# A change to a kernel

A Trainium2 kernel in raw Bass. Each change is traced through the code before it is run; then its result is given, and at the end why.

## The inputs

From the reference program:

~~~python
D_MODEL = 1024
BATCH = 1
SEQ = 512
DEPTH = 1
HEAD_DIM = 64
NORM_EPS = 1e-6
RWKV_HEADS = 8
RWKV_WIDTH = RWKV_HEADS * HEAD_DIM
LORA_DECAY = 64
LORA_AAA = 64
LORA_GATE = 128
RWKV_COLS = 3 * RWKV_WIDTH + LORA_DECAY + LORA_AAA + LORA_GATE
RWKV_SPLITS = (RWKV_WIDTH, 2 * RWKV_WIDTH, 3 * RWKV_WIDTH,
               3 * RWKV_WIDTH + LORA_DECAY, 3 * RWKV_WIDTH + LORA_DECAY + LORA_AAA)
RWKV_GN_EPS = 64e-5
CONV_WIDTH = 512
CONV_K = 3
CONV_COLS = 3 * CONV_WIDTH
ATTN_GROUPS = ((128, 1), (512, 4), (2048, 16))
HEADS_PER_GROUP = 4
ATTN_HEADS = HEADS_PER_GROUP * len(ATTN_GROUPS)
ATTN_WIDTH = ATTN_HEADS * HEAD_DIM
ATTN_COLS = 3 * ATTN_WIDTH
ATTN_OUT_WIDTH = HEADS_PER_GROUP * HEAD_DIM
ALIBI_MAX_EXP = 8.0
N_BRANCH = 3
GATE_COLS = N_BRANCH * D_MODEL
IN_COLS = RWKV_COLS + CONV_COLS + ATTN_COLS + GATE_COLS
IN_SPLITS = (RWKV_COLS, RWKV_COLS + CONV_COLS, RWKV_COLS + CONV_COLS + ATTN_COLS)
D_FF = ((8 * D_MODEL + 767) // 768) * 256
~~~

The reference program's inputs, by name, type and shape:

~~~text
x: float32 [1, 512, 1024]
norm_mix_pre: float32 [1, 1024]
norm_mix_post: float32 [1, 1024]
norm_ffn_pre: float32 [1, 1024]
norm_ffn_post: float32 [1, 1024]
w_in: float32 [1, 1024, 8704]
rwkv_mu: float32 [1, 1792]
rwkv_w0: float32 [1, 512]
rwkv_w_up: float32 [1, 64, 512]
rwkv_a0: float32 [1, 512]
rwkv_a_up: float32 [1, 64, 512]
rwkv_g_up: float32 [1, 128, 512]
rwkv_k_k: float32 [1, 512]
rwkv_k_a: float32 [1, 512]
rwkv_r_k: float32 [1, 8, 64]
rwkv_ln_w: float32 [1, 512]
rwkv_ln_b: float32 [1, 512]
conv_w: float32 [1, 3, 512]
w_branch: float32 [1, 1280, 1024]
w_out: float32 [1, 1024, 1024]
w_ffn_in: float32 [1, 1024, 5632]
w_ffn_out: float32 [1, 2816, 1024]
~~~

## The kernel

This version passes the check below. Parts that the changes do not touch are left out, as marked.

~~~python
import math
from contextlib import ExitStack
import concourse.bass as bass
from concourse import mybir
def hybrid_layer(nc, x, norm_mix_pre, norm_mix_post, norm_ffn_pre, norm_ffn_post, w_in, rwkv_mu,
                 rwkv_w0, rwkv_w_up, rwkv_a0, rwkv_a_up, rwkv_g_up, rwkv_k_k, rwkv_k_a, rwkv_r_k,
                 rwkv_ln_w, rwkv_ln_b, conv_w, w_branch, w_out, w_ffn_in, w_ffn_out, out, spill):
    F = mybir.dt.float32
    R = mybir.dt.float32r
    I32 = mybir.dt.int32
    ALU = mybir.AluOpType
    ACT = mybir.ActivationFunctionType
    AX = mybir.AxisListType.X
    P = 128
    SEQ, D = x.shape[1], x.shape[2]
    NT = SEQ // P
    KT = D // P
    HD = 64
    NH = rwkv_r_k.shape[1]
    RW = NH * HD
    NJ = RW // P
    CW = conv_w.shape[2]
    CJ = CW // P
# ... lines 24 to 28 left out
    FT = w_ffn_out.shape[1] // P
# ... lines 30 to 36 left out
    BT = 2 * NJ + 2
    NORM_EPS, GN_EPS = 1e-6, 64e-5
    DECAY = math.exp(-0.5)
    NEG = -3.0e38
    PAD = 2
    PITCH = SEQ + PAD
    LEVELS = 6
    SC = 256
# ... lines 45 to 50 left out
    N_MERGE, N_OUT, N_FIN, N_FOUT = D // SC, KT // 2, FT, FT // 2
    S_ATT = N_WIN
    S_MERGE = S_ATT + 1
    S_OUT = S_MERGE + N_MERGE
    S_FIN = S_OUT + N_OUT
    S_FOUT = S_FIN + N_FIN
    N_SLOTS = S_FOUT + N_FOUT
# ... lines 58 to 63 left out
    C_CONV = C_RK + NJ
    C_PRE = C_CONV + 3 * CJ
# ... lines 66 to 71 stand in the diff
            return (4 * math.prod(shape[1:]) + 31) // 32 * 32
        def fixed(name, shape, dt=F):
# ... lines 74 to 79 left out
        a_hi = fixed("a_hi", [P, KT, SEQ], R)
        a_lo = fixed("a_lo", [P, KT, SEQ], R)
        ident = fixed("ident", [P, P])
        causal = fixed("causal", [P, 2, P])
        chunk_run = fixed("chunk_run", [P, SEQ])
        head_rows = nc.alloc_sbuf_tensor_at("head_rows", [P, 2 * P], F, offset=top[0])
# ... lines 86 to 89 left out
        params = fixed("params", [P, 68])
        stat = fixed("stat", [P, 64])
        small = fixed("small", [P, 128])
        ARENA = top[0]
        def arena(name, shape, offset, dt=F):
            assert ARENA + offset + size(shape) <= nc.sbuf_usable_end, (name, offset)
            return nc.alloc_sbuf_tensor_at(name, shape, dt, offset=ARENA + offset), offset + size(shape)
# ... lines 97 to 103 stand in the diff
        AT_Q = up32(ATT_T * PITCH * 4)
        y_c, AT_TAIL = arena("y_c", [P, 2, SEQ], AT_YC)
        param_rows, _ = arena("param_rows", [64, P], AT_TAIL + 5 * 4 * SEQ + 4096)
        PITCH4 = 4 * PITCH
        qk_sorted, o = arena("qk_sorted", [P, 2, 4, SEQ], AT_C)
        assert o <= AT_Q
# ... lines 110 to 132 left out
        wt, _ = arena("wt", [P, NH, P], o)
        cum, o = arena("cum", [P, NJ, P], e)
        tt, _ = arena("tt", [P, NH, P], e)
# ... lines 136 to 138 left out
        qb, _ = arena("qb", [P, NH, HD], o)
        sq, o = arena("sq", [P, NJ, P], e)
        xs, _ = arena("xs", [P, NH, HD], e)
        k2, e = arena("k2", [P, NJ, P], o)
        us, _ = arena("us", [P, NH, HD], o)
# ... lines 144 to 148 left out
        assert o <= AT_YC, (o, AT_YC)
# ... lines 150 to 153 left out
        y1, o = arena("y1", [P, NH, HD], o)
        y2, o = arena("y2", [P, NH, HD], o)
        ln_wb, o = arena("ln_wb", [P, 2, RW], o)
        y_a, o = arena("y_a", [P, NJ, SEQ], o)
        merged, o = arena("merged", [P, KT, SEQ], 0)
        gain_mix, o = arena("gain_mix", [P, D], max(o, up32(3 * CJ * PITCH * 4)))
        assert o <= AT_C
        y_hi, o = arena("y_hi", [P, BT, SEQ], AT_C, R)
        y_lo, o = arena("y_lo", [P, BT, SEQ], o, R)
        g_att, o = arena("g_att", [P, KT, SEQ], o)
        g_ab, o = arena("g_ab", [P, 2, 2, 2, SEQ], o)
        tmp, o = arena("tmp", [P, 2, SEQ], o)
        x_in, _ = arena("x_in", [P, NT, D], AT_C)
        f_hi, o = arena("f_hi", [P, FT, SEQ], 0, R)
        f_lo, o = arena("f_lo", [P, FT, SEQ], o, R)
        x1, o = arena("x1", [P, NT, D], o)
        gain_ffn, o = arena("gain_ffn", [P, D], o)
        f_sig, e = arena("f_sig", [P, SEQ], o)
        f_act, e = arena("f_act", [P, SEQ], e)
        squares, _ = arena("squares", [P, D], o)
        row, e = arena("row", [P, D], e)
        h2_tok, o = arena("h2_tok", [P, NT, D], 0)
        h2_f32, o = arena("h2_f32", [P, KT, SEQ], o)
        ps = ctx.enter_context(nc.psum_tensor("ps", [P, 8, SEQ], F))
        class Signal:
            def __init__(self, name, per=1):
                self.sem, self.per = ctx.enter_context(nc.semaphore(name)), per
            def at(self, turn=0, k=0):
                return turn * self.per + k + 1
        def sem(name):
            return ctx.enter_context(nc.semaphore(name))
        raw_loaded = [sem("raw_loaded_even"), sem("raw_loaded_odd")]
        hi_ready, lo_ready, slot_used = sem("hi_ready"), sem("lo_ready"), sem("slot_used")
        x_loaded, rows_loaded, ups_loaded = [sem("x_loaded_0"), sem("x_loaded_1")], sem("rows_loaded"), sem("ups_loaded")
# ... lines 188 to 192 left out
        xin_loaded, gains_loaded, out_stored = sem("xin_loaded"), sem("gains_loaded"), sem("out_stored")
# ... lines 194 to 200 stand in the diff
        scores_done, scores_max, probs_ready = sem("scores_done"), sem("scores_max"), sem("probs_ready")
# ... lines 202 to 218 left out
        y_std, y_ready, y_turned, y_a_ready = Signal("y_std"), Signal("y_ready"), Signal("y_turned"), Signal("y_a_ready")
# ... lines 220 to 226 stand in the diff
        block = ctx.enter_context(nc.Block())
        def cols(j0, n=1, lo=PAD, width=SEQ):
            return proj[:, j0:j0 + n, lo:lo + width]
        def q_row(gi, hh, which):
            rows, j = slice(HD * (hh % 2), HD * (hh % 2) + HD), hh // 2
            if gi == 0:
                return proj[rows, ATT_T + which * AJ + j, PAD:PAD + SEQ]
# ... lines 234 to 242 left out
        def over(ap, shape):
            return ap.unsqueeze(2).broadcast_to(shape)
# ... lines 245 to 247 left out
        def blocks(gi):
# ... lines 249 to 254 stand in the diff
        class Chain:
            def __init__(self, eng, s):
                self.eng, self.sem, self.base, self.k, self.per, self.turn = eng, s, 0, 0, 0, 0
            def link(self, ins):
                self.k += 1
                ins.then_inc(self.sem, 1)
                self.eng.wait_ge(self.sem, self.turn * self.per + self.base + self.k)
            def loop(self, per):
                self.base, self.k, self.per = self.base + self.k, 0, per
            def begin(self, turn):
                self.turn, self.k = turn, 0
            def end(self, turns):
                assert self.k == self.per, (self.k, self.per)
# ... lines 268 to 274 left out
        def _(sp):
# ... lines 276 to 280 left out
            def load(n, parts):
                b = par(n)
                if not (isinstance(n, int) and n < 2):
                    sp.wait_ge(lo_ready, n - 1)
                for dst, src in parts:
                    sp.dma_start(dst, src).then_inc(raw_loaded[b], 16)
# ... lines 287 to 290 left out
            sp.dma_start(x_tok[:, 0:2], x[0].rearrange("(t p) d -> p t d", p=P)[:, 0:2]).then_inc(x_loaded[0], 16)
            par.b = 0
            load(0, [(half8(0), wi[0])])
            sp.dma_start(x_tok[:, 2:4], x[0].rearrange("(t p) d -> p t d", p=P)[:, 2:4]).then_inc(x_loaded[1], 16)
# ... lines 295 to 302 left out
            sp.wait_ge(xm_ready.sem, NT)
            for b in range(2):
                sp.wait_ge(spilled[b], 16 * (3 * CJ // 4))
            sp.dma_start(cols(CONV_T, 3 * CJ), sd[:, SPILL_CONV:SPILL_CONV + 3 * CJ]).then_inc(conv_loaded, 16)
            par.b = (S_REST + 1) % 2
            load(S_REST + 1, [(half8(par.b), wi[S_REST + 1])])
            sp.wait_ge(y_a_ready.sem, NT)
            for b in range(2):
                sp.wait_ge(spilled[b], 16 * (NT * PER_T // 2))
            sp.dma_start(cols(ATT_T, 3 * AJ), sd[:, SPILL_ATT:SPILL_ATT + 3 * AJ]).then_inc(qkv_loaded, 16)
# ... lines 313 to 316 left out
            load(S_ATT, [(half2(par.b), wb[:, 2 * NJ:BT, :])])
            for g in range(N_MERGE):
                par.b = (S_MERGE + g) % 2
                load(S_MERGE + g, [(half8(par.b), wb[:, 0:2 * NJ, g * SC:(g + 1) * SC])])
                if g == 0:
                    for b in range(2):
                        sp.wait_ge(spilled[b], SPILLED[b])
                    sp.wait_ge(y_lo_ready, BT)
                    sp.wait_ge(y_hi_ready, BT)
                    gate = [sd[:, SPILL_GATE + br * KT:SPILL_GATE + (br + 1) * KT] for br in range(3)]
                    sp.dma_start(g_att[:], gate[2]).then_inc(g_att_loaded, 16)
                if g >= 2:
                    sp.wait_ge(pair_merged, g - 1)
                for br in range(2):
                    sp.dma_start(g_ab[:, g % 2, br], gate[br][:, 2 * g:2 * g + 2]).then_inc(g_ab_loaded[g % 2], 16)
                if g == 0:
                    sp.dma_start(gain_mix[:], norm_mix_post.broadcast_to((P, D))).then_inc(gains_loaded, 16)
            for m in range(N_OUT):
                par.b = (S_OUT + m) % 2
                load(S_OUT + m, [(half2(par.b), wo[m])])
            sp.wait_ge(slot_used, S_OUT)
            sp.wait_ge(pair_merged, N_MERGE)
            sp.dma_start(x_in[:], x[0].rearrange("(t p) d -> p t d", p=P)).then_inc(xin_loaded, 16)
            sp.dma_start(gain_ffn[:], norm_ffn_post.broadcast_to((P, D))).then_inc(gain_ffn_loaded, 16)
            wf2 = w_ffn_in[0].rearrange("(k p) (half n two c) -> n two half p k c", p=P, c=P, half=2, two=2)
            with sp.Fori(0, N_FIN // 2, 1) as i:
                for b in range(2):
                    par.b = (S_FIN + b) % 2
                    dst = w_raw[:, par.b].rearrange("p (k half c) -> p k half c", k=KT, half=2)
                    load(i * 2 + (S_FIN + b), [(dst[:, :, 0], wf2[i, b, 0]), (dst[:, :, 1], wf2[i, b, 1])])
# ... lines 347 to 349 left out
            sp.wait_ge(out_stored, 16 * NT)
        def raw_value(n, i=None, stride=2):
            extra = sum(1 for m in range(S_FIN, min(n + 1, S_FOUT)) if m % 2 == n % 2)
            value = 16 * (n // 2 + 1 + extra)
            if i is None:
                return value
            return i * (stride // 2 * (32 if n >= S_FIN else 16)) + value
        @block.gpsimd
        def _(pool):
# ... lines 359 to 388 left out
            def low(n, b):
                pool.wait_ge(hi_ready, n + 1)
                g.tensor_tensor(w_lo[:, b], w_raw[:, b], w_hi[:, b].bitcast(F), ALU.subtract).then_inc(lo_ready, 1)
# ... lines 392 to 395 left out
            g.iota(dist_i[:], [[-1, 2 * P]], base=P, channel_multiplier=1).then_inc(dist_ready, 1)
# ... lines 397 to 399 left out
            g.affine_select(out=head_rows[:], in_=head_rows[:], compare_op=ALU.is_ge, fill=0.0, base=HD - 1,
                                 pattern=[[-1, 2 * P]], channel_multiplier=HD).then_inc(dist_ready, 1)
            with pool.Fori(S_REST // 2 + 1, N_SLOTS // 2, 1) as i:
# ... lines 403 to 405 left out
        def _(act):
# ... lines 407 to 409 left out
            def high(n, loaded, b):
                act.wait_ge(raw_loaded[b], loaded)
# ... lines 412 to 420 stand in the diff
                act.dma_start(param_rows[c:c + n, :], src.rearrange("(a b) -> a b", b=P)).then_inc(rows_loaded, 16)
            act.dma_start(param_rows[C_RK:C_RK + NJ, :], rwkv_r_k[0].rearrange("(a b) c -> a (b c)", b=2)).then_inc(rows_loaded, 16)
            act.dma_start(param_rows[C_CONV:C_CONV + 3 * CJ, :],
                          conv_w[0].rearrange("k (a b) -> (k a) b", b=P)).then_inc(rows_loaded, 16)
# ... lines 425 to 448 stand in the diff
            beside = spill[0:2 * NT * PER_T].rearrange("(i k two) p s -> i k p two s", k=PER_T, two=2)
            def rwkv(T):
                def need(sig_, k=0):
                    act.wait_ge(sig_.sem, sig_.at(T, k))
                def evacuate(q):
# ... lines 454 to 459 left out
                    else:
                        act.wait_ge(slot_used, T * PER_T + (N_RWKV + k + 1))
                    s.copy(spill_buf[:, b, half], ps[:, 6 + half]).then_inc(spill_copied, 1)
# ... lines 463 to 471 left out
                s.activation(sq[:], kk[:], ACT.Square).then_inc(sq_ready.sem, 1)
# ... lines 473 to 476 left out
                s.copy(g_tok[:], ps[:, 2].rearrange("p (h c) -> p h c", h=NH)).then_inc(g_ready.sem, 1)
# ... lines 478 to 481 left out
                s.activation(cum[:], cum[:], ACT.Exp, scale=DECAY).then_inc(exps_ready.sem, 1)
                evacuate(2)
                need(ssq_ready)
                s.activation(sq[:], sq[:], ACT.Sqrt).then_inc(norm_ready.sem, 1)
# ... lines 486 to 490 left out
                s.copy(v_tok[:], ps[:, 0].rearrange("p (h c) -> p h c", h=NH)).then_inc(toks_ready.sem, 1)
                for lv in range(LEVELS):
                    need(w_done, lv)
                    s.copy(wt[:], ps[:, 3:5].rearrange("p a (h t) -> p (a h) t", t=P)).then_inc(w_ready.sem, 1)
                    if lv in (2, 4):
                        evacuate(5 + lv // 2)
                for c in range(2):
                    r = slice(HD * c, HD * c + HD)
                    need(x_done, c)
                    s.copy(xs[r], ps[r, 4].rearrange("p (h v) -> p h v", h=NH)).then_inc(x_ready.sem, 1)
                    need(u_done, c)
                    s.copy(us[r], ps[r, 1].rearrange("p (h v) -> p h v", h=NH)).then_inc(u_ready.sem, 1)
# ... lines 503 to 505 left out
                s.activation(y2[:], y1[:], ACT.Square).then_inc(y_sq.sem, 1)
                evacuate(9)
                need(y_var)
                s.activation(small[:, 48:48 + NH], small[:, 48:48 + NH], ACT.Sqrt).then_inc(y_std.sem, 1)
# ... lines 510 to 512 left out
                dst = y_a[:].rearrange("p j (t c) -> p j t c", c=P)
                s.copy(dst[:, :, T], ps[:, 0].rearrange("p (j c) -> p j c", j=NJ)).then_inc(y_a_ready.sem, 1)
# ... lines 515 to 517 left out
            def keep(m, bank):
                n, b = S_REST + m, (S_REST - N_RWKV + m) % 2
                act.wait_ge(slot_used, n + 1)
                act.wait_ge(spilled[b], 16 * ((n - N_RWKV) // 2))
                s.copy(spill_buf[:, b], ps[:, bank:bank + 2]).then_inc(spill_copied, 2)
# ... lines 523 to 533 left out
            for u in range(n_units + 1):
                if u < n_units:
                    gi, hh = ATT_UNITS[u]
                    act.wait_ge(scores_max, u + 1)
                    for t in range(NT):
# ... lines 539 to 542 left out
                        last = s.activation(p_buf[:, u % 2, c], p_buf[:, u % 2, c], ACT.Exp, bias=less_top(u)[:, t:t + 1],
                                            accum_out=sum_of(gi, t)[:, hh:hh + 1])
                    last.then_inc(probs_ready, 1)
                if u > 0:
# ... lines 547 to 550 left out
                    if ATT_UNITS[w][0] == 0:
                        s.copy(pt_buf[:, w % 2], ps[:, 4:6].rearrange("p a b -> p (a b)")[:, 0:2 * SEQ - P]).then_inc(probs_t_ready, 1)
                    else:
                        s.copy(pt_buf[:, w % 2, 0:SEQ], ps[:, 4 + w % 2]).then_inc(probs_t_ready, 1)
            act.wait_ge(mix_max, 1)
            s.activation(weights[0:HG], weights[0:HG], ACT.Exp).then_inc(mix_exp, 1)
            keep(N_LEFT - 1, 6)
            def y_part(t):
# ... lines 559 to 565 stand in the diff
                act.wait_ge(g_ab_loaded[g % 2], 32 * (g // 2 + 1))
                s.activation(g_ab[:, g % 2], g_ab[:, g % 2], ACT.Sigmoid).then_inc(g_ab_ready, 1)
# ... lines 568 to 571 left out
            for g in range(N_MERGE):
                high(S_MERGE + g + 2, raw_value(S_MERGE + g + 2), (S_MERGE + g) % 2)
                act.wait_ge(pair_merged, g + 1)
# ... lines 575 to 599 stand in the diff
                    act.wait_ge(slot_used, n + S_FIN + 1)
                    s.activation(f_sig[:], ps[:, (S_FIN + b) % 2 * 2], ACT.Sigmoid).then_inc(silu_sig, 1)
                    high(n + S_FIN + 2, raw_value(S_FIN + 2 + b, i) if not isinstance(i, int) else raw_value(S_FIN + 2 + b + 2 * i),
                         (S_FIN + b) % 2)
                    act.wait_ge(f_act_ready, n + 1)
                    dst = f_hi[:].rearrange("p (n two) t -> p n two t", two=2)
                    s.copy(dst[:, i, b], f_act[:]).then_inc(f_hi_ready, 1)
            with act.Fori(0, N_FIN // 2 - 1, 1) as i:
                ffn_in(i)
# ... lines 609 to 644 stand in the diff
                v.tensor_copy(cols(2 * n, 2), ps[:, 2 * (n % 2):2 * (n % 2) + 2]).then_inc(proj_out, 1)
            dve.wait_ge(proj_out, N_RWKV)
# ... lines 647 to 650 left out
            def rwkv(T):
# ... lines 652 to 655 left out
                def par(c, n=NJ):
                    return over(params[:, c:c + n], (P, n, P))
# ... lines 658 to 661 left out
                v.tensor_tensor(xm[:], xm[:], now, ALU.add).then_inc(xm_ready.sem, 1)
# ... lines 663 to 666 left out
                v.tensor_tensor(sig[:, 1], ps[:, 1].rearrange("p (j t) -> p j t", j=NJ), par(C_A0), ALU.add).then_inc(z_ready.sem, 1)
# ... lines 668 to 673 left out
                v.tensor_tensor(prev[:], cum[:], sig[:, 0], ALU.subtract).then_inc(sums_run.sem, 1)
# ... lines 675 to 696 left out
                for h in range(NH):
                    need(mt_done, h)
                    v.tensor_tensor(mt[:, h].rearrange("p (a b) t -> p a b t", a=2),
                                    ps[:, 1 + h % 3].rearrange("p (a b t) -> p a b t", a=2, b=2),
                                    causal[:].unsqueeze(1).broadcast_to((P, 2, 2, P)), ALU.mult).then_inc(mt_ready.sem, 1)
                need(bonus_done)
                link(v.tensor_copy(small[:, 56:56 + NH], ps[:, 5, 0:NH]))
                for lv in range(LEVELS):
                    need(q_done, lv)
                    v.tensor_tensor(qb[:], ps[:, 0].rearrange("p (h c) -> p h c", h=NH),
                                    level_mask[:, lv].unsqueeze(1).broadcast_to((P, NH, HD)), ALU.mult).then_inc(q_ready.sem, 1)
                    dst = first_half[lv](tt[:])
                    if lv == 0:
                        need(q_ready, 0)
                        add = qb[:].rearrange("p h (n b) -> p h n b", b=1)
                    else:
                        need(t_done, lv - 1)
                        need(w_done, lv - 1)
                        add = ps[:, 1].rearrange("p (h n b) -> p h n b", h=NH, b=1 << lv)
                    hn = "p h n b -> p (h n) b"
                    v.tensor_tensor(dst.rearrange(hn), dst.rearrange(hn), add.rearrange(hn), ALU.add).then_inc(t_ready.sem, 1)
                for c in range(2):
# ... lines 719 to 721 left out
                    v.tensor_tensor(st, st, over(small[:, 64 + 8 * c:72 + 8 * c], (P, NH, HD)), ALU.mult).then_inc(s_ready.sem, 1)
# ... lines 723 to 727 left out
                v.tensor_tensor(y1[:], y_ps, over(small[:, 40:40 + NH], full), ALU.subtract).then_inc(y_mid.sem, 1)
                need(y_sq)
                link(v.tensor_reduce(small[:, 48:48 + NH], y2[:], AX, ALU.add))
                v.tensor_scalar(small[:, 48:48 + NH], small[:, 48:48 + NH], 1.0 / HD, GN_EPS, ALU.mult, ALU.add).then_inc(y_var.sem, 1)
# ... lines 732 to 836 left out
            v.reciprocal(den[row4, 1], den[row4, 0]).then_inc(mix_den, 1)
            for j in range(2):
                dve.wait_ge(spread, 1 if j == 0 else 2)
                term = p_buf[:, j, 0:SEQ]
                link(v.tensor_tensor(y_c[:, j], o_win[:, j], ps[:, NG * j], ALU.mult))
                for gi in range(1, NG):
                    link(v.tensor_tensor(term, o_dil[:, gi - 1, j], ps[:, NG * j + gi], ALU.mult))
                    link(v.tensor_tensor(y_c[:, j], y_c[:, j], term, ALU.add))
# ... lines 845 to 847 left out
            last.then_inc(y_c_ready, 1)
# ... lines 849 to 856 stand in the diff
            for k in range(KT):
# ... lines 858 to 860 left out
            for g in range(N_MERGE):
                dve.wait_ge(slot_used, S_MERGE + g + 1)
                dve.wait_ge(g_ab_ready, g + 1)
                pair = merged[:, 2 * g:2 * g + 2]
                for br in range(2):
                    b0 = 4 * (g % 2) + 2 * br
                    link(v.tensor_tensor(tmp[:], ps[:, b0:b0 + 2], g_ab[:, g % 2, br], ALU.mult))
                    last = v.tensor_tensor(pair, pair, tmp[:], ALU.add)
                    if br == 0:
                        link(last)
# ... lines 871 to 892 stand in the diff
                    bank = (S_FIN + b) % 2 * 2
# ... lines 894 to 897 left out
                    lo_ = f_lo[:].rearrange("p (n two) t -> p n two t", two=2)
# ... lines 899 to 912 stand in the diff
            def three(dst, w0, w1, a0, a1, first, last):
                t_.matmul(dst, w0, a0, start=first, stop=False)
                t_.matmul(dst, w0, a1, start=False, stop=False)
                return t_.matmul(dst, w1, a0, start=False, stop=last)
            def by_channel(b, bank, ahi, alo, col_tiles=2):
                wh = w_hi[:, b].rearrange("p (k c) -> p k c", k=KT)
                wl = w_lo[:, b].rearrange("p (k c) -> p k c", k=KT)
                for m in range(col_tiles):
                    c = slice(m * P, (m + 1) * P)
                    for k in range(KT):
                        last = three(ps[:, bank + m], wh[:, k, c], wl[:, k, c], ahi[:, k], alo[:, k], k == 0, k == KT - 1)
                return last
# ... lines 925 to 951 stand in the diff
                    pe.wait_ge(lo_ready, n + 1)
                    if not isinstance(i, int):
                        pe.wait_ge(proj_out, n - 1)
                    by_channel(b, 2 * b, a_hi, a_lo).then_inc(slot_used, 1)
# ... lines 956 to 959 left out
            by_channel(n % 2, 2 * (n % 2), a_hi, a_lo).then_inc(slot_used, 1)
# ... lines 961 to 963 left out
            def rwkv(T):
# ... lines 965 to 970 left out
                def fill(count):
                    for _ in range(count):
# ... lines 973 to 984 left out
                        if kt == KT - 1:
                            last.then_inc(slot_used if half else first_tile, 1)
# ... lines 987 to 995 left out
                t_.matmul(ps[:, 2], xm[:, RT - 1], g_up[:], start=True, stop=True).then_inc(g_done.sem, 1)
                fill(2)
                need(sq_ready)
                t_.matmul(ps[:, 3], head_ones[:], sq[:].rearrange("p j t -> p (j t)"), start=True, stop=True).then_inc(ssq_done.sem, 1)
# ... lines 1000 to 1005 left out
                for h in range(NH):
# ... lines 1007 to 1013 left out
                    t_.matmul(ps[:, bank, 2 * P:4 * P], heads(kd, h), rhs, start=True, stop=True).then_inc(mt_done.sem, 1)
# ... lines 1015 to 1020 left out
                for lv in range(LEVELS):
# ... lines 1022 to 1024 left out
                    for h in range(NH):
                        src = ident[:] if lv == 0 else tt[:, h]
# ... lines 1027 to 1097 left out
            def left(m, bank):
                pe.wait_ge(lo_ready, S_REST + m + 1)
                by_channel((S_REST + m) % 2, bank, a_hi, a_lo).then_inc(slot_used, 1)
# ... lines 1101 to 1104 left out
            for t in range(AJ):
                vt = cols(ATT_T + 2 * AJ + t)[:, 0]
                for blk in range(NT):
                    src = vt[:, blk * P:(blk + 1) * P] if t < 2 else sort_tokens(vt)[:, blk]
# ... lines 1109 to 1112 left out
            def scores(u):
                gi, hh = ATT_UNITS[u]
                q, k = q_row(gi, hh, 0), q_row(gi, hh, 1)
                for n in range(NT):
                    if gi == 0:
                        k0 = max(0, n - 1)
                        dst = ps[:, 2 * (u % 2) + n // 2, (n % 2) * 2 * P + (P if n == 0 else 0):(n % 2 + 1) * 2 * P]
                    else:
                        k0 = n
                        dst = ps[:, 2 * (u % 2), n * P:(n + 1) * P]
# ... lines 1123 to 1161 left out
            def spread_rows(dst, rows, j):
                return t_.matmul(dst, head_rows[0:HG, j * P:(j + 1) * P], rows, start=True, stop=True)
# ... lines 1164 to 1170 left out
            for gi in range(NG):
                spread_rows(ps[:, NG + gi], weights[0:HG, gi], 1)
# ... lines 1173 to 1179 stand in the diff
            wl = w_lo[:, b].rearrange("p (k c) -> p k c", k=2)
            for m in range(KT):
                c = slice(m * P, (m + 1) * P)
# ... lines 1183 to 1188 stand in the diff
                wh = w_hi[:, b].rearrange("p (k c) -> p k c", k=KT)
                wl = w_lo[:, b].rearrange("p (k c) -> p k c", k=KT)
# ... lines 1191 to 1193 left out
                for br in range(2):
                    for m in range(2):
                        c = slice(m * P, (m + 1) * P)
# ... lines 1197 to 1199 left out
                                         k == 0, k == NJ - 1)
# ... lines 1201 to 1214 stand in the diff
                    pe.wait_ge(lo_ready, n + S_FIN + 1)
                    if not isinstance(i, int):
                        pe.wait_ge(f_act_ready, n - 1)
                    par = (S_FIN + b) % 2
                    by_channel(par, 2 * par, a_hi, a_lo).then_inc(slot_used, 1)
            passes(pe, ffn_in, N_FIN // 2)
            pe.wait_ge(f_lo_ready, N_FIN)
            for m in range(N_FOUT):
                pe.wait_ge(lo_ready, S_FOUT + m + 1)
                by_token((S_FOUT + m) % 2, lambda k: f_hi[:, 2 * m + k], lambda k: f_lo[:, 2 * m + k],
                         m == 0, m == N_FOUT - 1).then_inc(slot_used, 1)
_INS = ["x", "norm_mix_pre", "norm_mix_post", "norm_ffn_pre", "norm_ffn_post", "w_in", "rwkv_mu", "rwkv_w0", "rwkv_w_up",
# ... lines 1227 to 1244 left out
~~~

## The check

Each version is built for the chip and then run in the instruction-level simulator with its race detector on. The run must end, and the outputs must be finite and agree with the reference within bounds. A version can fail by a data race, a semaphore race, a deadlock, NaN or inf, wrong values, a read of memory that it has not written, or a refusal by the build. The simulator fills memory that was never written with NaN and refuses most reads of bytes that still belong to an earlier tile.

## Change 1, to the kernel above

~~~diff
--- before.py
+++ after.py
@@ -66,6 +66,7 @@
     C_FPRE = C_PRE + KT
     N_ROWS = C_FPRE + KT
     C_OMKA = 64
+    S_X, S_Z, S_EPS = 0, 16, 60
     with ExitStack() as ctx:
         top = [(nc.sbuf_base + 63) // 64 * 64]
         def size(shape):
@@ -97,7 +98,8 @@
         def up32(n):
             return (n + 31) // 32 * 32
         x_tok, o = arena("x_tok", [P, NT, D], 0)
-        h_f32, _ = arena("h_f32", [P, KT, SEQ], o)
+        h_f32, o = arena("h_f32", [P, KT, SEQ], o)
+        sq_x, o = arena("sq_x", [P, D], o)
         proj, AT_YC = arena("proj", [P, PROJ_T, PITCH], 0)
         AT_S = up32(RT * PITCH * 4)
         AT_C = up32((RT + CJ) * PITCH * 4)
@@ -194,7 +196,7 @@
         gain_ffn_loaded = sem("gain_ffn_loaded")
         dve_chain, act_chain, pool_chain = sem("dve_chain"), sem("act_chain"), sem("pool_chain")
         consts_ready, params_ready, rows_turned = sem("consts_ready"), sem("params_ready"), sem("rows_turned")
-        sums_ready, root_ready, h_ready = sem("sums_ready"), sem("root_ready"), sem("h_ready")
+        root_ready, rstd_ready, h_ready = sem("root_ready"), sem("rstd_ready"), sem("h_ready")
         turned, scaled, a_hi_ready, a_lo_ready = sem("turned"), sem("scaled"), sem("a_hi_ready"), sem("a_lo_ready")
         proj_out = sem("proj_out")
         v_turned, v_ready = sem("v_turned"), sem("v_ready")
@@ -220,7 +222,7 @@
         state_zero = sem("state_zero")
         y_hi_ready, y_lo_ready = sem("y_hi_ready"), sem("y_lo_ready")
         att_merged, pair_merged, merged_ready = sem("att_merged"), sem("pair_merged"), sem("merged_ready")
-        z_sums, z_var, z_std, x1_ready = sem("z_sums"), sem("z_var"), sem("z_std"), sem("x1_ready")
+        z_tile_done, z_root, x1_ready = sem("z_tile_done"), sem("z_root"), sem("x1_ready")
         silu_sig, f_act_ready, f_hi_ready, f_lo_ready = sem("silu_sig"), sem("f_act_ready"), sem("f_hi_ready"), sem("f_lo_ready")
         row_ready = sem("row_ready")
         SPILLED = [16 * sum(1 for n in range(N_RWKV, N_WIN) if (n - N_RWKV) % 2 == b) for b in range(2)]
@@ -249,6 +251,7 @@
             if gi == 0:
                 return [(n, k) for n in range(NT) for k in range(max(0, n - 1), n + 1)]
             return [(r, r) for r in range(NT)]
+        PART_ORDER = [*range(2 * NJ, BT), *range(2 * NJ)]
         top_of = lambda gi, t=slice(0, NT): small[:, 0:NG * NT * HG].rearrange("p (g t h) -> p g t h", g=NG, t=NT)[:, gi, t]
         sum_of = lambda gi, t=slice(0, NT): stat[:, 0:NG * NT * HG].rearrange("p (g t h) -> p g t h", g=NG, t=NT)[:, gi, t]
         less_top = lambda u: small[:, 48 + NT * (u % 2):48 + NT * (u % 2) + NT]
@@ -412,9 +415,30 @@
                 if not (isinstance(n, int) and n < 2):
                     act.wait_ge(slot_used, n - 1)
                 s.copy(w_hi[:, b], w_raw[:, b]).then_inc(hi_ready, 1)
-            def rstd_root(sums_sem, value, done, c, n, scale, eps):
-                act.wait_ge(sums_sem, value)
-                s.activation(stat[:, c:c + n], stat[:, c:c + n], ACT.Sqrt).then_inc(done, 1)
+            def root_mean_square(src, junk, c, done):
+                link(s.activation(junk, src, ACT.Square, accum_out=stat[:, c:c + 1]))
+                s.activation(stat[:, c:c + 1], stat[:, c:c + 1], ACT.Sqrt, bias=stat[:, S_EPS:S_EPS + 1],
+                             scale=1.0 / D).then_inc(done, 1)
+            def z_root_of(t, turn, slots):
+                if t < NT - 1:
+                    act.wait_ge(z_tile_done, turn * (NT - 1) + t + 1)
+                else:
+                    act.wait_ge(slot_used, slots)
+                root_mean_square(ps[:, 2 * t:2 * t + 2].rearrange("p a b -> p (a b)"), squares[:], S_Z + t, z_root)
+            def normed(turn, src, dst, f32, junk, ready, ahead):
+                lag = 1 if turn else 0
+                for i in range(NT + 2):
+                    ahead(i)
+                    j = i - lag
+                    if 0 <= j < NT:
+                        ready(j)
+                        root_mean_square(src[:, j], junk, S_X + j, root_ready)
+                        act.wait_ge(rstd_ready, turn * NT + j + 1)
+                        s.activation(dst[:, j], src[:, j], ACT.Copy, scale=stat[:, S_X + j:S_X + j + 1]).then_inc(h_ready, 1)
+                    if i >= 2:
+                        c = slice((i - 2) * P, (i - 1) * P)
+                        act.wait_ge(scaled, turn * NT + i - 1)
+                        s.copy(a_hi[:, :, c], f32[:, :, c]).then_inc(a_hi_ready, 1)
             rows = [(rwkv_mu[0], RT, C_MU), (rwkv_w0[0], NJ, C_W0), (rwkv_a0[0], NJ, C_A0), (rwkv_k_k[0], NJ, C_KK),
                     (rwkv_k_a[0], NJ, C_KA), (norm_mix_pre[0], KT, C_PRE), (norm_ffn_pre[0], KT, C_FPRE)]
             for src, n, c in rows:
@@ -425,24 +449,11 @@
             act.dma_start(lora_up[0:HD, :], rwkv_w_up[0]).then_inc(ups_loaded, 16)
             act.dma_start(lora_up[HD:P, :], rwkv_a_up[0]).then_inc(ups_loaded, 16)
             act.dma_start(g_up[:], rwkv_g_up[0]).then_inc(ups_loaded, 16)
-            for t in range(NT):
-                if t % 2 == 0:
-                    act.wait_ge(x_loaded[t // 2], 16)
-                last = s.activation(h_f32[:, 2 * t:2 * t + 2], x_tok[:, t], ACT.Square, accum_out=stat[:, t:t + 1])
-            last.then_inc(sums_ready, 1)
             act.wait_ge(params_ready, 1)
             act.dma_start(ln_wb[:, 0], rwkv_ln_w.broadcast_to((P, RW))).then_inc(ln_loaded, 16)
             act.dma_start(ln_wb[:, 1], rwkv_ln_b.broadcast_to((P, RW))).then_inc(ln_loaded, 16)
-            rstd_root(sums_ready, 2, root_ready, 0, NT, 1.0 / D, NORM_EPS)
-            def parts_of(src, c_gain, base):
-                for k in range(KT):
-                    act.wait_ge(turned, base + k + 1)
-                    s.activation(src[:, k], ps[:, k], ACT.Copy, scale=params[:, c_gain + k:c_gain + k + 1]).then_inc(scaled, 1)
-                for k in range(KT):
-                    act.wait_ge(scaled, base + k + 1)
-                    s.copy(a_hi[:, k], src[:, k]).then_inc(a_hi_ready, 1)
-            high(0, raw_value(0), 0)
-            parts_of(h_f32, C_PRE, 0)
+            normed(0, x_tok, x_tok, h_f32, sq_x[:], lambda j: act.wait_ge(x_loaded[j // 2], 16),
+                   lambda i: high(0, raw_value(0), 0) if i == 2 else None)
             high(1, raw_value(1), 1)
             for n in range(2, N_RWKV + 2):
                 high(n, raw_value(n), n % 2)
@@ -559,7 +570,7 @@
                 return y_a[:, t] if t < NJ else cols(CONV_T + t - NJ)[:, 0] if t < 2 * NJ else y_c[:, t - 2 * NJ]
             act.wait_ge(y_c_ready, 1)
             act.wait_ge(y_a_ready.sem, NT)
-            for t in range(BT):
+            for t in PART_ORDER:
                 s.copy(y_hi[:, t], y_part(t)).then_inc(y_hi_ready, 1)
             high(S_ATT + 2, raw_value(S_ATT + 2), (S_ATT + 2) % 2)
             def gates(g):
@@ -575,25 +586,11 @@
                 s.copy(a_hi[:, 2 * g:2 * g + 2], merged[:, 2 * g:2 * g + 2]).then_inc(merged_ready, 1)
                 if g + 2 < N_MERGE:
                     gates(g + 2)
-            for m in range(N_OUT):
+            for m in range(N_OUT - 1):
                 high(S_OUT + m + 2, raw_value(S_OUT + m + 2), (S_OUT + m) % 2)
-            def post_norm(slots, turn):
-                act.wait_ge(slot_used, slots)
-                for t in range(NT):
-                    link(s.activation(squares[:], ps[:, 2 * t:2 * t + 2].rearrange("p a b -> p (a b)"), ACT.Square,
-                                      accum_out=stat[:, 16 + t:17 + t]))
-                s.copy(stat[:, 24:24 + NT], stat[:, 16:16 + NT]).then_inc(z_sums, 1)
-                act.wait_ge(z_var, turn + 1)
-                s.activation(stat[:, 24:24 + NT], stat[:, 24:24 + NT], ACT.Sqrt).then_inc(z_std, 1)
-            post_norm(S_FIN, 0)
-            for t in range(NT):
-                act.wait_ge(x1_ready, t + 1)
-                last = s.activation(squares[:], x1[:, t], ACT.Square, accum_out=stat[:, t:t + 1])
-                if t < NT - 1:
-                    link(last)
-            last.then_inc(sums_ready, 1)
-            rstd_root(sums_ready, 4, root_ready, 0, NT, 1.0 / D, NORM_EPS)
-            parts_of(h2_f32, C_FPRE, KT)
+            normed(1, x1, h2_tok, h2_f32, squares[:], lambda j: act.wait_ge(x1_ready, j + 1),
+                   lambda i: z_root_of(i, 0, S_FIN) if i < NT else None)
+            high(S_FIN + 1, raw_value(S_FIN + 1), (S_FIN + 1) % 2)
             def ffn_in(i):
                 for b in range(2):
                     n = i * 2 + b
@@ -609,36 +606,50 @@
             ffn_in(N_FIN // 2 - 1)
             for m in range(N_FOUT - 2):
                 high(S_FOUT + m + 2, raw_value(S_FOUT + m + 2), (S_FOUT + m) % 2)
-            post_norm(N_SLOTS, 1)
-            for t in range(NT):
-                act.wait_ge(row_ready, t + 1)
-                act.dma_start(out[0].rearrange("(t p) d -> t p d", p=P)[t], x1[:, t]).then_inc(out_stored, 16)
+            for t in range(NT + 1):
+                if t < NT:
+                    z_root_of(t, 1, N_SLOTS)
+                if t > 0:
+                    act.wait_ge(row_ready, t)
+                    act.dma_start(out[0].rearrange("(t p) d -> t p d", p=P)[t - 1], x1[:, t - 1]).then_inc(out_stored, 16)
         @block.vector
         def _(dve):
             v = nc.vector
             ch = Chain(dve, dve_chain)
             link = ch.link
-            def recip_root(root, value, c, n):
+            def recip_root(root, value, c, done=None):
                 dve.wait_ge(root, value)
-                link(v.reciprocal(stat[:, c:c + n], stat[:, c:c + n]))
-            def mean_plus(src, dst, n, scale, eps, done):
-                v.tensor_scalar(dst, src, scale, eps, ALU.mult, ALU.add).then_inc(done, 1)
+                last = v.reciprocal(stat[:, c:c + 1], stat[:, c:c + 1])
+                link(last) if done is None else last.then_inc(done, 1)
+            def add_normed(t, turn, xin, gain, dst, done):
+                recip_root(z_root, turn * NT + t + 1, S_Z + t)
+                link(v.scalar_tensor_tensor(out=row[:], in0=ps[:, 2 * t:2 * t + 2].rearrange("p a b -> p (a b)"),
+                                            scalar=stat[:, S_Z + t:S_Z + t + 1], in1=gain[:], op0=ALU.mult, op1=ALU.mult))
+                v.tensor_tensor(dst[:, t], xin[:, t], row[:], ALU.add).then_inc(done, 1)
+                dve.wait_ge(done, t + 1)
+            def normed(turn, c_gain, f32, base, ahead):
+                lag = 1 if turn else 0
+                for i in range(NT + 2):
+                    j = i - lag
+                    if 0 <= j < NT:
+                        recip_root(root_ready, turn * NT + j + 1, S_X + j, rstd_ready)
+                    ahead(i)
+                    if 1 <= i <= NT:
+                        t = i - 1
+                        dve.wait_ge(turned, turn * NT + t + 1)
+                        v.tensor_tensor(f32[:, :, t * P:(t + 1) * P],
+                                        ps[:, 2 * t:2 * t + 2].rearrange("p a (b c) -> p (a b) c", c=P),
+                                        over(params[:, c_gain:c_gain + KT], (P, KT, P)), ALU.mult).then_inc(scaled, 1)
+                    if i >= 2:
+                        c = slice((i - 2) * P, (i - 1) * P)
+                        dve.wait_ge(a_hi_ready, turn * NT + i - 1)
+                        v.tensor_tensor(a_lo[:, :, c], f32[:, :, c], a_hi[:, :, c].bitcast(F), ALU.subtract).then_inc(a_lo_ready, 1)
+            link(v.memset(stat[:, S_EPS:S_EPS + 1], NORM_EPS))
             dve.wait_ge(rows_turned, 1)
             link(v.tensor_copy(params[:, 0:N_ROWS], ps[:, 7, 0:N_ROWS]))
             v.tensor_scalar(params[:, C_OMKA:C_OMKA + NJ], params[:, C_KA:C_KA + NJ], -1.0, 1.0, ALU.mult, ALU.add).then_inc(params_ready, 1)
-            dve.wait_ge(sums_ready, 1)
-            mean_plus(stat[:, 0:NT], stat[:, 0:NT], NT, 1.0 / D, NORM_EPS, sums_ready)
-            def norm_rows(src, dst, root_value):
-                recip_root(root_ready, root_value, 0, NT)
-                for t in range(NT):
-                    v.tensor_scalar(dst[:, t], src[:, t], stat[:, t:t + 1], None, ALU.mult).then_inc(h_ready, 1)
-            def low_parts(src, base):
-                for k in range(KT):
-                    dve.wait_ge(a_hi_ready, base + k + 1)
-                    v.tensor_tensor(a_lo[:, k], src[:, k], a_hi[:, k].bitcast(F), ALU.subtract).then_inc(a_lo_ready, 1)
-            norm_rows(x_tok, x_tok, 1)
-            low_parts(h_f32, 0)
-            dve.wait_ge(a_lo_ready, KT)
+            normed(0, C_PRE, h_f32, 0, lambda i: None)
+            dve.wait_ge(a_lo_ready, NT)
             link(v.memset(proj[:, 0:RT, 0:PAD], 0.0))
             for n in range(N_RWKV):
                 dve.wait_ge(slot_used, n + 1)
@@ -849,8 +860,8 @@
             dve.wait_ge(y_c_ready, 1)
             def y_part(t):
                 return y_a[:, t] if t < NJ else cols(CONV_T + t - NJ)[:, 0] if t < 2 * NJ else y_c[:, t - 2 * NJ]
-            for t in range(BT):
-                dve.wait_ge(y_hi_ready, t + 1)
+            for i, t in enumerate(PART_ORDER):
+                dve.wait_ge(y_hi_ready, i + 1)
                 v.tensor_tensor(y_lo[:, t], y_part(t), y_hi[:, t].bitcast(F), ALU.subtract).then_inc(y_lo_ready, 1)
             dve.wait_ge(slot_used, S_ATT + 1)
             dve.wait_ge(g_att_ready, 1)
@@ -871,22 +882,9 @@
                 last.then_inc(pair_merged, 1)
                 dve.wait_ge(merged_ready, g + 1)
                 v.tensor_tensor(a_lo[:, 2 * g:2 * g + 2], pair, a_hi[:, 2 * g:2 * g + 2].bitcast(F), ALU.subtract).then_inc(a_lo_ready, 1)
-            def post_norm(turn, xin, gain, dst, done):
-                dve.wait_ge(z_sums, turn + 1)
-                v.tensor_scalar(stat[:, 24:24 + NT], stat[:, 24:24 + NT], 1.0 / D, NORM_EPS, ALU.mult, ALU.add).then_inc(z_var, 1)
-                recip_root(z_std, turn + 1, 24, NT)
-                for t in range(NT):
-                    link(v.scalar_tensor_tensor(out=row[:], in0=ps[:, 2 * t:2 * t + 2].rearrange("p a b -> p (a b)"),
-                                                scalar=stat[:, 24 + t:25 + t], in1=gain[:], op0=ALU.mult, op1=ALU.mult))
-                    v.tensor_tensor(dst[:, t], xin[:, t], row[:], ALU.add).then_inc(done, 1)
-                    dve.wait_ge(done, t + 1)
             dve.wait_ge(gains_loaded, 16)
             dve.wait_ge(xin_loaded, 16)
-            post_norm(0, x_in, gain_mix, x1, x1_ready)
-            dve.wait_ge(sums_ready, 3)
-            mean_plus(stat[:, 0:NT], stat[:, 0:NT], NT, 1.0 / D, NORM_EPS, sums_ready)
-            norm_rows(x1, h2_tok, 2)
-            low_parts(h2_f32, KT)
+            normed(1, C_FPRE, h2_f32, KT, lambda i: add_normed(i, 0, x_in, gain_mix, x1, x1_ready) if i < NT else None)
             def ffn_in(i):
                 for b in range(2):
                     n = i * 2 + b
@@ -899,14 +897,15 @@
                     hi_ = f_hi[:].rearrange("p (n two) t -> p n two t", two=2)
                     v.tensor_tensor(lo_[:, i, b], f_act[:], hi_[:, i, b].bitcast(F), ALU.subtract).then_inc(f_lo_ready, 1)
                     dve.wait_ge(f_lo_ready, n + 1)
-            dve.wait_ge(a_lo_ready, KT + N_MERGE + KT)
+            dve.wait_ge(a_lo_ready, NT + N_MERGE + NT)
             ch.loop(2)
             with dve.Fori(0, N_FIN // 2, 1) as i:
                 ch.begin(i)
                 ffn_in(i)
             ch.end(N_FIN // 2)
             dve.wait_ge(gain_ffn_loaded, 16)
-            post_norm(1, x1, gain_ffn, x1, row_ready)
+            for t in range(NT):
+                add_normed(t, 1, x1, gain_ffn, x1, row_ready)
         @block.tensor
         def _(pe):
             t_ = nc.tensor
@@ -925,27 +924,29 @@
             def by_token(b, ahi, alo, first, final):
                 wh = w_hi[:, b].rearrange("p (k c) -> p k c", k=2)
                 wl = w_lo[:, b].rearrange("p (k c) -> p k c", k=2)
-                for k in range(2):
-                    for t in range(NT):
-                        s_ = slice(t * P, (t + 1) * P)
+                for t in range(NT):
+                    s_ = slice(t * P, (t + 1) * P)
+                    for k in range(2):
                         for half in range(2):
                             c = slice(half * SEQ, (half + 1) * SEQ)
                             last = three(ps[:, 2 * t + half], ahi(k)[:, s_], alo(k)[:, s_], wh[:, k, c], wl[:, k, c],
                                          first and k == 0, final and k == 1)
+                    if final and t < NT - 1:
+                        last.then_inc(z_tile_done, 1)
                 return last
             pe.wait_ge(consts_ready, 1)
             pe.wait_ge(rows_loaded, 16 * 9)
             t_.transpose(ps[:, 7, 0:N_ROWS], param_rows[0:N_ROWS, :], ident[0:N_ROWS, 0:N_ROWS]).then_inc(rows_turned, 1)
-            def turn_rows(src, base):
-                pe.wait_ge(h_ready, base + NT)
-                for k in range(KT):
-                    for t in range(NT):
-                        last = t_.transpose(ps[:, k, t * P:(t + 1) * P], src[:, t, k * P:(k + 1) * P], ident[:])
+            def turn_rows(src, turn):
+                for t in range(NT):
+                    pe.wait_ge(h_ready, turn * NT + t + 1)
+                    for k in range(KT):
+                        last = t_.transpose(ps[:, 2 * t + k // 4, k % 4 * P:(k % 4 + 1) * P], src[:, t, k * P:(k + 1) * P], ident[:])
                     last.then_inc(turned, 1)
             pe.wait_ge(params_ready, 1)
             turn_rows(x_tok, 0)
-            pe.wait_ge(scaled, KT)
-            pe.wait_ge(a_lo_ready, KT)
+            pe.wait_ge(scaled, NT)
+            pe.wait_ge(a_lo_ready, NT)
             def proj_pair(i):
                 for b in range(2):
                     n = i * 2 + b
@@ -1173,7 +1174,7 @@
             for j in range(2):
                 last = spread_rows(ps[:, 6 + j], den[0:HG, 1], j)
             last.then_inc(spread, 1)
-            pe.wait_ge(y_lo_ready, BT)
+            pe.wait_ge(y_lo_ready, 2)
             pe.wait_ge(lo_ready, S_ATT + 1)
             b = S_ATT % 2
             wh = w_hi[:, b].rearrange("p (k c) -> p k c", k=2)
@@ -1183,6 +1184,7 @@
                 for k in range(2):
                     last = three(ps[:, m], wh[:, k, c], wl[:, k, c], y_hi[:, 2 * NJ + k], y_lo[:, 2 * NJ + k], k == 0, k == 1)
             last.then_inc(slot_used, 1)
+            pe.wait_ge(y_lo_ready, BT)
             pe.wait_ge(att_merged, 1)
             for g in range(N_MERGE):
                 b = (S_MERGE + g) % 2
@@ -1201,14 +1203,13 @@
                 last.then_inc(slot_used, 1)
             pe.wait_ge(pair_merged, N_MERGE)
             for m in range(N_OUT):
-                pe.wait_ge(a_lo_ready, KT + m + 1)
+                pe.wait_ge(a_lo_ready, NT + m + 1)
                 pe.wait_ge(lo_ready, S_OUT + m + 1)
                 by_token((S_OUT + m) % 2, lambda k: a_hi[:, 2 * m + k], lambda k: a_lo[:, 2 * m + k],
                          m == 0, m == N_OUT - 1).then_inc(slot_used, 1)
-            pe.wait_ge(x1_ready, NT)
-            turn_rows(h2_tok, NT)
-            pe.wait_ge(scaled, 2 * KT)
-            pe.wait_ge(a_lo_ready, KT + N_MERGE + KT)
+            turn_rows(h2_tok, 1)
+            pe.wait_ge(scaled, 2 * NT)
+            pe.wait_ge(a_lo_ready, NT + N_MERGE + NT)
             def ffn_in(i):
                 for b in range(2):
                     n = i * 2 + b
~~~

### Trace

1. The hunks in order.
 - Constants S_X=0, S_Z=16, S_EPS=60 index `stat` [P,64].
 - The arena gains `sq_x` [P,D] after `h_f32`.
 - `sums_ready`, `z_sums`, `z_var`, `z_std` go; `rstd_ready`, `z_tile_done`, `z_root` come.
 - `PART_ORDER` puts attention parts 2NJ..BT-1 first.
 - ACT gets `root_mean_square`, `z_root_of`, `normed`; the opening squares, `parts_of` and `post_norm` go; the tail interleaves roots and stores.
 - DVE gets `recip_root` per column, `add_normed`, `normed`, and a memset of column 60.
 - PE: `by_token` runs t outermost and increments `z_tile_done`; `turn_rows` goes per token tile; the attention slot waits `y_lo_ready` 2, then BT.

2. Space and overlap of `sq_x`. Bytes per partition: x_tok 4·1024·4=16384, h_f32 8·512·4=16384, sq_x 4096, so it ends at 36864. `proj` is at offset 0 and larger: RT is 14 (RWKV_COLS 1792/128), CJ 4, and the attention tiles follow. `param_rows` lies at AT_TAIL+..., beyond proj; `ln_wb` is written by DMA after `params_ready`, at a late offset past the `s`-type tiles. Could `ln_wb` or another early tile sit within 36864? proj spans PROJ_T·514·4; RT+CJ alone (18 tiles) gives 37008, and AT_C is up32 of (RT+CJ)·PITCH·4=37024. Does the chain holding ln_wb start at AT_S=up32(14·2056)=28800 or later? Its start is in left-out lines. With AT_S, [P,NJ,P]-sized tiles (2048 bytes) and others precede ln_wb. The many tiles (mt, tt, wt, kk, qb, sq, and more) come first: `mt` alone is [P,8,4·128] at 16384 bytes, so ln_wb lies past 36864 if mt precedes it. Early-loaded `lora_up` and `g_up` have unprinted positions, and no printed line puts them below 36864.

3. Opening on ACT, turn 0, lag 0. i=0: waits x_loaded[0], Square of x_tok[:,0] into sq_x with accumulator stat[:,0], link, Sqrt with bias stat[:,60], inc root_ready, wait rstd_ready 1, Copy with scale stat[:,0] in place to x_tok[:,0], inc h_ready. Is the memset of column 60 visible to ACT? DVE's memset is linked, precedes params_ready, and ACT waits `params_ready` 1. Ordered. Does a link exist in ACT scope? `link(s.activation(...))` was used in the old `post_norm`, so yes. Square junk rewritten each tile on ACT: the previous Square was linked. Closed.

4. Deadlock trace turn 0. DVE: i=0 recip root_ready≥1, inc rstd_ready; i=1 recip root 2, then wait turned 1, scaled; i=2 recip 3, turned 2, scaled, then waits a_hi_ready 1. ACT at i=2: high(0), which waits raw_loaded[0] 16 only, then root 3, rstd 3, copy, then scaled 1, a_hi 1. ACT's rstd 3 comes from DVE i=2 before anything later. DVE i=3: recip root 4; ACT i=3 posts it after a_hi 1. i=4: scaled 3, a_hi 3; i=5: scaled 4, a_hi 4. DVE at i=4 needs turned 4, PE after h_ready 4. No cycle. PE waits params_ready, satisfied. x_loaded[1] comes on SP after load(0), unblocked.

5. PSUM banks turn 0. PE writes banks 2t, 2t+1; for t=3 these are 6 and 7. The params transpose used bank 7, read by DVE before params_ready. DVE reads banks 2t for t while PE writes 2(t+1). Distinct banks. The read view: "p a (b c) -> p (a b) c" gives k=4a+b, matching 2t+k//4. Output f32[:, :, t*P:(t+1)*P] is [P,8,128]. Matches. `scaled`: DVE's own low step reads f32 at i after a_hi_ready, which is after scaled. Ordered.

6. After turn 0: PE waits scaled 4 and a_lo 4, which covers a_hi. `proj` memset at cols 0:PAD overwrites x_tok and h_f32 after a_lo_ready 4; x_tok reads by PE finished, since turned 4. sq_x has been last written by ACT before h_ready 4. Does anything observe ACT's squares before proj writes there? root_ready 4 was awaited by DVE and follows the linked Square. The a_hi writes were awaited through a_hi_ready. Closed. ACT's waits per tile on shared semaphores are single-producer: root_ready ACT only, rstd_ready DVE only.

7. `high` order: formerly high(0), parts, high(1). Later high(n) for n=2.. in N_RWKV+2 remains. In the old code N_OUT loop m=0..3 ran high up to S_OUT+5 = S_FIN+1 (N_OUT=4). New: m up to 2, giving S_FIN; then S_FIN+1 after normed. Its w_hi slot needs slot_used ≥ S_FIN, which z_root_of(3) already waited. ffn_in then does S_FIN+2 onwards. Sequence unbroken. PE's last by_token m=3 needs lo_ready S_OUT+4, high(S_OUT+3): done in m=1. No cycle.

8. Turn 1, lag 1. ACT i=0: z_root_of(0) waits z_tile_done 1, squares banks 0,1, root z 1. DVE i=0: add_normed(0): z_root 1, reciprocal stat[16], row, x1[0], done. ACT i=1: z_root_of(1), then j=0: x1_ready 1, Square, Sqrt, rstd_ready 4+0+1=5, h2_tok copy. DVE i=1: j=0: recip root_ready 5 first, rstd 5; then add_normed(1) needs z_root 2, already posted before. Then t=0: turned 5, which needs h_ready 5. ACT posts that. Fine. i=2: ACT z_root_of(2), j=1 needs x1_ready 2 from DVE i=1: fine; then scaled 5 from DVE i=1: fine. DVE i=2: root 6, add_normed(2), turned 6, a_hi 5: ACT posts after h_ready 6. i=3: ACT z_root_of(3) waits slot_used S_FIN, PE. PE reaches turn_rows after. But DVE i=1 waits turned 5, needing PE past by_token's end, which depends on a_lo_ready 4+m+1 (merges done) and lo_ready, pool after high(S_OUT+3). No cycle. i=4: j=3; DVE t=3: banks 6,7 at turned 8. i=5 last. Good.

9. PSUM reuse in turn 1: PE transposes tile t into banks 2t,2t+1 after h_ready 4+t+1. Has DVE's add_normed(t), reading those banks, finished? h_ready follows x1_ready t+1, which follows row linked. ACT's Square of those banks is linked. Closed. While PE by_token works on tile t+1 the readers are in tile t banks. z_tile_done counts 3 for the first call: total 3, turn 1 base 3. `final and t < NT-1` sits after the k loop for the last m. Accumulation across m: each bank holds one group, start only at m=0,k=0; two matmul groups in different banks. Three's `last` stop flags match.

10. Buffers in turn 1. `squares` and `f_sig` share an offset, `row` follows squares, f_act in squares range. h2_tok at 0 over `merged` and perhaps gain_mix: h2_tok is 16384 bytes, merged 16384, so tile 0 to 3 overlay merged only; h2_f32 at 16384..32768 overlays `gain_mix` at max(16384, up32(12·2056=24672))=24672..28768. DVE writes h2_f32 tile 0 at i=1, [:, :, 0:128] for all k, so strided across 16384..32768.

11. Does that hit gain_mix while it is still needed? h2_f32[:,k,0:128] starts at 16384+2048k: k=4 at 24576..25088, k=5 at 26624..27136, k=6 at 28672. gain_mix occupies 24672..28768. DVE i=1 does add_normed(1), then writes h2_f32 tile 0 over gain_mix elements from byte 24672 to 25088 (gain columns 0..103), columns 488..615, and 1000..1023. Then i=2 add_normed(2) reads gain[:] in full and multiplies by the overwritten values. The old code finished all four tiles' post-norm before `parts_of` wrote h2_f32.

12. Is the offset certain? `merged, o = arena("merged", [P, KT, SEQ], 0)`, then `gain_mix` at `max(o, up32(3 * CJ * PITCH * 4))`, CJ=512/128=4, PITCH=514: 12·514·4=24672, a multiple of 32. `h2_tok` at 0 is 16384 bytes, `h2_f32` at 16384. The overlap holds. gain_mix is DMA-loaded once at g==0, so it is not restored. Write and read are both DVE: the write at i=1 is followed by waits on a_hi_ready and z_root, and a_hi_ready 5 is waited only at the end of i=2. Before add_normed(2) reads gain, DVE waits root_ready 6 and z_root 3. z_root 3 and root 6 come from ACT, not from `scaled`; in ACT's i=2, z_root_of(2) and root_mean_square(1) precede the scaled wait. So neither of these two waits covers DVE's own write to h2_f32 before its gain read.

13. Consequence for the detector. The Trainium skill's VectorE page says a same-engine read after a write is unsafe without a semaphore. Between the h2_f32 write and the gain read DVE runs the reciprocal of stat[18] linked, on dve_chain, whose wait concerns that reciprocal's own increment. dve_chain counts a later instruction in the strict-FIFO queue, so it may order the earlier write as well. If so, no race is reported and the values are simply wrong.

14. Size of the error: 256 of 1024 gain columns (104+128+24) become normalised activations for token tiles 2 and 3, and later tiles of h2 add more. x1 is then far off in the residual and `out`. Values stay finite, since gain is only multiplied.

15. Remaining places. PART_ORDER: attention parts first, y_lo_ready 2 covers y_hi and y_lo of 2NJ,2NJ+1; BT waited before merges. Tail: z_root 4+t+1, z_tile_done 3+t+1, squares vs f_act reads by ACT copy, already past. stat columns 16..19 and 60 outlive attention's stat[0:48] only if S_Z is rewritten: it is, by accumulators; column 60 is beyond 48 and no printed line rewrites it.

16. Forecast: finite wrong values, from `h2_f32` written over `gain_mix` before tiles 2 and 3 read it; a data-race report on the same bytes is the rival, since only FIFO plus a later chain wait separates them.

Verdict before the run: it gives wrong values (chance of passing: 5 in 100).

### Result

The version read memory that it had not written, or went out of bounds.

~~~text
RuntimeError: Attempt to read data for sbuf tensor gain_mix_115 (id: 72) accessed memory that's potentially conflicting with
  - h2_f32_131 (line 97, 
~~~

## Trying a fix

Steps 10 to 12 found this: the refused read of `gain_mix_115` is `add_normed` reading `gain_mix`, bytes 24672 to 28768, after `h2_f32_131`, bytes 16384 to 32768, was written. The message is cut inside its line 97 entry. The gain must lie beyond 32768, below `AT_C`.

~~~diff
--- before.py
+++ after.py
@@ -159,5 +159,5 @@
         y_a, o = arena("y_a", [P, NJ, SEQ], o)
         merged, o = arena("merged", [P, KT, SEQ], 0)
-        gain_mix, o = arena("gain_mix", [P, D], max(o, up32(3 * CJ * PITCH * 4)))
+        gain_mix, o = arena("gain_mix", [P, D], max(o + size([P, KT, SEQ]), up32(3 * CJ * PITCH * 4)))
         assert o <= AT_C
         y_hi, o = arena("y_hi", [P, BT, SEQ], AT_C, R)
~~~

`gain_mix` then takes bytes 32768 to 36864, past `h2_f32` and under `AT_C` at 37024, where `y_hi` and `x_in` start, so the printed assert holds. The new risk is an earlier tenant of those bytes; the DMA already follows `y_hi_ready` and `y_lo_ready` at `BT`. A left-out tile alive there, or a fault behind the first, remains possible. Chance of passing: 83 in 100.

The patched version passed the check.

The run confirms that separating `gain_mix` from `h2_f32` removes the refusal, and that no other fault stops this check; it was not run on a chip. The patch cures the fault and gives up no overlap of work. The first cause's "must lie beyond 32768, below `AT_C`" is too strong: any free range outside `h2_f32` would do. That no left-out tile was alive there is borne out only by the pass.

## Why change 1 failed

The check states the deciding rule: most reads of bytes that still belong to an earlier tile are refused, so a tile's bytes should not be read through that tile once another tile has written them and it has not written them again. Before the change, `post_norm(0, ...)` finished all four gain reads before any `h2_f32` write, which made the shared bytes safe.

A chip would likely be harmed: nothing reloads the gain, and two reciprocals run between write and read. The Trainium skill's VectorE page found stale reads only between consecutive unsynchronised operations. Not run on a chip.

The trace in hindsight. Steps 10 to 12 reached the real cause, and their offsets and the 256 columns of step 14 recount correctly. The wrong part is the choice of outcome in steps 13, 14 and 16: "finite wrong values", with a data race as rival. They assumed that the simulator would hand the overwritten bytes to the read. The refusal comes at the read itself, before any output is compared, so it comes ahead of wrong values.

Step 14 is right that later tiles add to the damage: by `add_normed(3)` tile 1 of `h2_f32` has been written as well, so 512 gain columns are lost for the last tile.

The message concerns ownership of the bytes, not step 13's same-engine ordering question. The patched version passed with the allocation alone changed and no wait added. That step also names only one of the two reciprocals between the write and the read, and leaves out that on the VectorE page one intervening operation removed the stale read.

To carry over. When a change interleaves two phases that used to run in sequence, compute the byte ranges of every buffer the later phase writes against every buffer the earlier phase still reads. If two named tensors overlap there and the write is ordered before the last read, expect this simulator to refuse most such reads rather than return wrong values.
